# A change to a kernel

A Trainium2 kernel in raw Bass. Each change is traced through the code before it is run; then its result is given, and at the end why.

## The inputs

From the reference program:

~~~python
D_MODEL = 1024
BATCH = 1
SEQ = 256
DEPTH = 2
N_A_LAYERS = (DEPTH + 1) // 2
N_B_LAYERS = DEPTH // 2
N_DENSE = (DEPTH + 1) // 2
N_MOE = DEPTH // 2
MLA_HEADS = 8
QK_NOPE = 128
QK_ROPE = 64
V_HEAD = 128
Q_LORA = 384
KV_LORA = 256
ROPE_THETA = 10000.0
Q_BLOCK = 128
SWA_HEADS = 16
SWA_KV_HEADS = 2
SWA_HEAD_DIM = 64
WINDOW = 128
BLOCK = 128
REL_BUCKETS = 32
REL_MAX_DIST = 128
D_FF = 2816
N_EXPERTS = 8
TOP_K = 2
D_FF_EXPERT = 3584
EPS = 1e-6
NEG_INF = -1e30
kernel_name = "yoco_mla_swa_sink_t5_moe_trunk"
_drawn_inputs = setup_inputs
def setup_inputs(seed: int = 0) -> dict:
    key = jax.random.key(seed)
    ks = iter(jax.random.split(key, 40))
    f32 = jnp.float32
    def w(shape, fan_in):
        return jax.random.normal(next(ks), shape, f32) * (fan_in ** -0.5)
    def gain(shape):
        return 1.0 + 0.1 * jax.random.normal(next(ks), shape, f32)
    def small(shape, s=0.02):
        return s * jax.random.normal(next(ks), shape, f32)
    x = jax.random.normal(next(ks), (BATCH, SEQ, D_MODEL), f32)
    offset = jax.random.randint(next(ks), (BATCH, 1), 0, 1024, dtype=jnp.int32)
    positions = (offset + jnp.arange(SEQ, dtype=jnp.int32)[None, :]).astype(jnp.int32)
    kvw = SWA_KV_HEADS * SWA_HEAD_DIM
    return {
        "x": x,
        "positions": positions,
        "mla_w_in": w((N_A_LAYERS, D_MODEL, Q_LORA + KV_LORA + QK_ROPE), D_MODEL),
        "mla_g_q": gain((N_A_LAYERS, Q_LORA)),
        "mla_g_kv": gain((N_A_LAYERS, KV_LORA)),
        "mla_w_uq": w((N_A_LAYERS, Q_LORA, MLA_HEADS * (QK_NOPE + QK_ROPE)), Q_LORA),
        "mla_w_ukv": w((N_A_LAYERS, KV_LORA, MLA_HEADS * (QK_NOPE + V_HEAD)), KV_LORA),
        "mla_w_o": w((N_A_LAYERS, MLA_HEADS * V_HEAD, D_MODEL), MLA_HEADS * V_HEAD),
        "kv_g": gain((D_MODEL,)),
        "kv_w": w((D_MODEL, 2 * kvw), D_MODEL),
        "kv_b": small((2 * kvw,)),
        "swa_w_q": w((N_B_LAYERS, D_MODEL, SWA_HEADS * SWA_HEAD_DIM), D_MODEL),
        "swa_b_q": small((N_B_LAYERS, SWA_HEADS * SWA_HEAD_DIM)),
        "swa_sinks": small((N_B_LAYERS, SWA_HEADS), 0.5),
        "swa_w_o": w((N_B_LAYERS, SWA_HEADS * SWA_HEAD_DIM, D_MODEL), SWA_HEADS * SWA_HEAD_DIM),
        "swa_b_o": small((N_B_LAYERS, D_MODEL)),
        "rel_bias": small((REL_BUCKETS, SWA_HEADS), 0.5),
        "g_attn": gain((DEPTH, D_MODEL)),
        "g_ffn": gain((DEPTH, D_MODEL)),
        "ffn_w_gate": w((N_DENSE, D_MODEL, D_FF), D_MODEL),
        "ffn_w_up": w((N_DENSE, D_MODEL, D_FF), D_MODEL),
        "ffn_w_down": w((N_DENSE, D_FF, D_MODEL), D_FF),
        "moe_w_router": w((N_MOE, D_MODEL, N_EXPERTS), D_MODEL),
        "moe_w_gate": w((N_MOE, N_EXPERTS, D_MODEL, D_FF_EXPERT), D_MODEL),
        "moe_w_up": w((N_MOE, N_EXPERTS, D_MODEL, D_FF_EXPERT), D_MODEL),
        "moe_w_down": w((N_MOE, N_EXPERTS, D_FF_EXPERT, D_MODEL), D_FF_EXPERT),
        "g_final": gain((D_MODEL,)),
    }
def setup_inputs(seed=0):
    import zlib
    import numpy as np
    out = dict(_drawn_inputs(seed))
    spreads = {}
    factors = {'swa_b_q': 5.837, 'swa_sinks': 7.107}
    for name, (base, spread) in spreads.items():
        noise = np.random.default_rng([zlib.crc32(name.encode()), seed]).standard_normal(out[name].shape)
        drawn = base * np.exp(spread * noise) if base else spread * noise
        out[name] = __import__('jax').numpy.asarray(drawn.astype(out[name].dtype))
    for name, factor in factors.items():
        out[name] = (out[name] * factor).astype(out[name].dtype)
    return out
~~~

## The kernel

This version passes the check below. Parts that the changes do not touch are left out, as marked.

~~~python
from contextlib import ExitStack
import numpy as np
import concourse.bass as bass
from concourse import mybir
ALU = mybir.AluOpType
ACT = mybir.ActivationFunctionType
AX = mybir.AxisListType
F32 = mybir.dt.float32
F32R = mybir.dt.float32r
BF16 = mybir.dt.bfloat16
I32 = mybir.dt.int32
U32 = mybir.dt.uint32
P = 128
D = 1024
KD = D // P
S = 256
# ... lines 17 to 23 left out
AH, KVH, HD = 16, 2, 64
G = AH // KVH
SWA_SCALE = float(HD ** -0.5)
WINDOW = 128
BUCKETS = 32
DFF = 2816
# ... lines 30 to 36 stand in the diff
SWEEPS = -(-S // SLOTS)
ITEMS_MAX = NE * SWEEPS
# ... lines 39 to 44 stand in the diff
C_INV = C_THR + 1
C_MH = C_INV + HALF
C_N = C_MH + TT
# ... lines 48 to 75 left out
class Semaphores:
    def __init__(self, sem):
# ... lines 78 to 92 left out
        self.act_chain = sem("act_chain")
# ... lines 94 to 169 left out
        self.route_mask = sem("route_mask")
        self.gate_arg = sem("gate_arg")
# ... lines 172 to 182 stand in the diff
        self.y_ready_a = sem("y_ready_a")
        self.y_ready_v = sem("y_ready_v")
        self.y_last = sem("y_last")
        self.sel_ready = sem("sel_ready")
        self.gath_mm = sem("gath_mm")
        self.xgT_ready_a = sem("xgT_ready_a")
        self.xgT_ready_v = sem("xgT_ready_v")
        self.selg_ready = sem("selg_ready")
        self.sgt_mm = sem("sgt_mm")
        self.sgt_ready = sem("sgt_ready")
        self.scat_mm = sem("scat_mm")
        self.h_added = sem("h_added")
def build(nc, x, positions, w_in, g_q, g_kv, w_uq, w_ukv, w_o, kv_g, kv_w, kv_b, swa_w_q, swa_b_q,
          swa_sinks, swa_w_o, swa_b_o, rel_bias, g_attn, g_ffn, f_gate, f_up, f_down, w_router,
          e_gate, e_up, e_down, g_final, consts, out):
    with ExitStack() as ctx:
# ... lines 199 to 205 left out
        ps = ctx.enter_context(nc.psum_tensor("ps", [P, 8, 512], F32))
        s = Semaphores(lambda name: ctx.enter_context(nc.semaphore(name)))
        slot_landed = [s.slot0, s.slot1, s.slot2, s.slot3, s.slot4, s.slot5, s.slot6]
        ring = sb("ring", [P, RING, SLOT])
        h = sb("h", [P, TT, D])
        xn = sb("xn", [P, TT, D])
        xT = sb("xT", [P, KD, S])
        xT2 = sb("xT2", [P, KD, S])
        arena = sb("arena", [P, 12288])
# ... lines 215 to 230 left out
        ident = cst[:, C_ID:C_ID + P]
        def gcol(base, k):
            return vecT[:, base + k:base + k + 1]
        used = [0]
        def carve(n, pattern=None, **dims):
            v = arena[:, used[0]:used[0] + n]
            used[0] += n
            return v.rearrange(pattern, **dims) if pattern else v
# ... lines 239 to 257 left out
        used[0] = 2 * 6 * S
# ... lines 259 to 270 left out
        assert used[0] <= 12288
# ... lines 272 to 274 left out
        posk = sb("posk", [P, 96])
        tabs_h = sb("tabs_h", [P, 2, 64])
# ... lines 277 to 284 stand in the diff
        sv = carve(TT * P, "p (t n) -> p t n", t=TT)
        spT = carve(2 * 3 * P, "p (k n) -> p k n", k=2)
        grow = carve(D)
        assert used[0] <= BIAS0
        used[0] = BIAS0 + AH * 3 * P
        sstat = carve(8 * 2 * AH, "p (a b n) -> p a b n", a=8, b=2)
        soT = xT2
        bo_row = xn[:, 0, :]
        used[0] = 0
        sel = carve(TT * SLOTS, "p (t n) -> p t n", t=TT)
# ... lines 295 to 309 stand in the diff
        win, wuq, wukv, wo = (rows_of(w[0]) for w in (w_in, w_uq, w_ukv, w_o))
        fg, fu, fd = (rows_of(w[0]) for w in (f_gate, f_up, f_down))
        kvw, swq, swo = rows_of(kv_w), rows_of(swa_w_q[0]), rows_of(swa_w_o[0])
        stream = [
            ("win_q", win[:, :, 0:QL], KD, QL, s.latq_mm, 2),
            ("win_kv", win[:, :, QL:QL + KVL + ROPE], KD, KVL + ROPE, s.latkv_mm, 2),
# ... lines 316 to 331 left out
        NU = len(units)
# ... lines 333 to 336 left out
        def used_up(q):
            if units[q][0] == "d":
                return s.fdown_mm, 1 + max(n for n, d in enumerate(downs) if d[3] == q)
            return s.fgu_mm, sum(1 for u in units[:q + 1] if u[0] != "d")
# ... lines 341 to 352 left out
        def ffn_piece(kind, c):
            name, n, last = "f%s%d" % (kind, c), f_cols(c), units_of(kind, c)[-1]
# ... lines 355 to 362 left out
        stream += [
            ("kvw", kvw, KD, 256, s.sv_mm, 2),
            ("wq0", swq[:, 0:4, :], 4, D, s.sq_mm, 4),
            ("wq1", swq[:, 4:8, :], 4, D, s.sq_mm, 4),
            ("swo0", swo[:, :, 0:512], KD, 512, s.swo_mm, 4),
            ("swo1", swo[:, :, 512:1024], KD, 512, s.swo_mm, 4),
# ... lines 369 to 378 stand in the diff
            n = where[name]
            _, _, k, cols, _, _ = stream[n]
            return ring[:, slot_of[n], 0:k * cols].rearrange("p (k n) -> p k n", k=k)
        def weights_here(eng, name):
            n = where[name]
            eng.wait_ge(slot_landed[slot_of[n]], 16 * fill_of[n])
        def unit_of_weights(q):
            kind, c, k0, nk, cols = units[q]
# ... lines 387 to 410 stand in the diff
        def hidden_T_place(part, c, t):
            j0 = 0 if c < FCH - 1 else 4
            return part[:, j0:j0 + f_cols(c) // P, t * P:(t + 1) * P]
        def hidden_T_rows(part, c):
            j0 = 0 if c < FCH - 1 else 4
            return part[:, j0:j0 + f_cols(c) // P, :]
        def hidden_T_bank(c, t):
            c0 = 0 if c < FCH - 1 else t * f_cols(c)
# ... lines 419 to 423 left out
        def _(sp):
            for t, landed in enumerate((s.x_loaded0, s.x_loaded1)):
                sp.dma_start(h[:, t, :], x[0, t * P:(t + 1) * P, :]).then_inc(landed, 16)
# ... lines 427 to 438 left out
            sp.dma_start(cst[:], consts).then_inc(s.consts_loaded, 16)
            for dst, src in loads:
                sp.dma_start(dst, src, allow_slow_non_contiguous=dst.dtype == I32).then_inc(s.smalls_loaded, 16)
            for n, (name, src, k, cols, _, _) in enumerate(stream):
                old = earlier_fill(n, slot_of[n])
# ... lines 444 to 474 stand in the diff
            sp.wait_ge(s.counts_ready, 1)
            items = sp.value_load(n_items[0:1, 0:1], min_val=NE, max_val=ITEMS_MAX)
            for sweep in range(1, SWEEPS):
                with sp.If(items > sweep * NE):
                    with sp.Fori(0, NE) as e:
# ... lines 480 to 482 left out
            sp.wait_ge(s.out_stored, 32)
        @block.gpsimd
        def _(pool):
# ... lines 486 to 495 left out
            def rstd(dst, src, n=1):
                done[0] += 1
                pool.wait_ge(s.ms_ready, done[0])
                nc.gpsimd.tensor_tensor(stat[:, dst:dst + n], stat[:, src:src + n], cst[:, C_MH:C_MH + n], ALU.pow).then_inc(s.rstd_ready, 1)
# ... lines 500 to 504 left out
            for dst, src in more:
                pool.dma_start(dst, src).then_inc(s.biasrows_loaded, 16)
# ... lines 507 to 517 left out
            pool.dma_start(bo_row, swa_b_o[0:1, :].to_broadcast([P, D])).then_inc(s.rel_loaded, 16)
            pool.dma_start(grow, g_ffn[1:2, :].to_broadcast([P, D])).then_inc(s.rel_loaded, 16)
            pool.wait_ge(s.rel_loaded, 16 * 10)
            pool.wait_ge(s.xn_ready, 6)
            for t in range(TT):
                nc.gpsimd.tensor_tensor(h[:, t, :], h[:, t, :], bo_row, ALU.add).then_inc(s.bo_added, 1)
# ... lines 524 to 532 stand in the diff
            def squares(t):
                act.activation(xn[:, t, :], h[:, t, :], ACT.Square, accum_out=stat[:, t:t + 1]).then_inc(s.ssq_ready, 1)
# ... lines 535 to 539 left out
            act.copy(vecT[:], ps[:, 0, 0:V_N]).then_inc(s.vecT_ready, 1)
# ... lines 541 to 549 left out
            for u in range(8):
                if u == 2:
# ... lines 552 to 555 left out
                    act.copy(krT, ps[:, 1, 0:S]).then_inc(s.krT_ready, 1)
                act.wait_ge(s.qk_mm, u + 1)
                dst = qT if u < 4 else kT
                act.copy(dst[:, 2 * (u % 4):2 * (u % 4) + 2, :], ps[:, QK_BANK[u], :].rearrange("p (k n) -> p k n", k=2)).then_inc(s.qk_ready, 1)
            for n in range(4):
                t, half = n // 2, n % 2
                act.wait_ge(s.ukv_v_mm, n + 1)
                act.copy(v_rows[:, t, half * 512:(half + 1) * 512], ps[:, n, :]).then_inc(s.v_ready, 1)
# ... lines 564 to 590 left out
            for q in range(2, NU + 2):
                if q < NU:
                    w_hi_part(q)
                kind, c = units[q - 2][:2]
# ... lines 595 to 627 left out
            def spT_evac(i):
# ... lines 629 to 631 left out
                act.copy(spT[:, i % 2, :], ps[:, i % 2, 0:3 * P]).then_inc(s.spT_ready, 1)
            def swa_out(i):
                g, v = i // 2, i % 2
                part = 64 * (g % 2)
                act.wait_ge(s.spv_mm, i + 1)
                act.copy(soT[part:part + 64, 4 * v + g // 2, :], ps[part:part + 64, 6 + i % 2, 0:S]).then_inc(s.soT_ready, 1)
# ... lines 638 to 659 left out
            for t in range(TT):
                act.wait_ge(s.h_attn1, 2 * t + 2)
# ... lines 662 to 708 stand in the diff
                    act_item(i, False)
                with act.Else():
                    act_item(i, True)
            for t in range(TT):
                act.wait_ge(s.h_added, items * 4 + (2 * t + 3))
                act.activation(xT[:].rearrange("p k n -> p (k n)")[:, t * D:(t + 1) * D], h[:, t, :], ACT.Square,
                               accum_out=stat[:, t:t + 1]).then_inc(s.ssq_ready, 1)
            orow = out[0].rearrange("(t p) d -> t p d", p=P)
            for t in range(TT):
                act.wait_ge(s.xn_ready, 9 + t)
                act.dma_start(orow[t], xn[:, t, :]).then_inc(s.out_stored, 16)
        @block.tensor
        def _(pe):
# ... lines 722 to 728 left out
            pe.transpose(ps[:, 0, 0:V_N], vecs[:], ident[0:V_N, 0:V_N]).then_inc(s.vecT_mm, 1)
# ... lines 730 to 788 left out
            for n in range(4):
                t, half = n // 2, n % 2
# ... lines 791 to 800 left out
            def scores(i):
                b, part = i % 4, 64 * (i % 2)
# ... lines 803 to 859 left out
            def gu_passes(q, t):
                kind, c, k0, nk, cols = units[q]
# ... lines 862 to 864 left out
            def gu_unit(q):
                kind, c, k0, _, _ = units[q]
# ... lines 867 to 954 left out
            def sq_products(u):
# ... lines 956 to 959 left out
                for j in range(2):
                    g = 2 * u + j
                    for k in range(KD):
                        for v in range(KVH):
                            c0 = (v * G + g) * HD
# ... lines 965 to 967 left out
            def sscores(i):
# ... lines 969 to 973 left out
                b, part = 2 + i % 3, 64 * v
# ... lines 975 to 985 left out
            def spv(i):
# ... lines 987 to 990 left out
                part = 64 * (g % 2)
# ... lines 992 to 1004 left out
            def swo_product(n, tiles, first, last):
                t, half = n // 2, n % 2
# ... lines 1007 to 1055 left out
            pe.matmul(ps[:, 1, 8:16], tri, m1, start=False, stop=True)
            pe.matmul(ps[:, 1, 16:24], ones, m0, start=True, stop=False)
            pe.matmul(ps[:, 1, 16:24], ones, m1, start=False, stop=True).then_inc(s.route_cum_mm, 1)
# ... lines 1059 to 1065 stand in the diff
                thirds = [slots[:, 32 * j:32 * j + 32] for j in range(3)]
                for j in range(3):
                    pe.matmul(ps[32 * j:32 * j + 32, bank, :], thirds[j], left, start=first, stop=last)
                pe.matmul(ps[SLOTS:P, bank, :], thirds[2], right, start=first, stop=last)
                for j, cols in ((0, 0), (1, 0), (0, LASTQ), (1, LASTQ)):
# ... lines 1071 to 1104 stand in the diff
                pe.wait_ge(s.selg_ready, i * 2 + 3)
# ... lines 1106 to 1164 stand in the diff
            def link(ins):
                chain[0] += 1
                ins.then_inc(s.dve_chain, 1)
                dve.wait_ge(s.dve_chain, chain[0])
            squares, norms = [0], [0]
            def mean_squares(dst, src, width, n=1, tiles=1):
# ... lines 1171 to 1173 left out
                dve.tensor_scalar(stat[:, dst:dst + n], stat[:, src:src + n], 1.0 / width, EPS, ALU.mult, ALU.add).then_inc(s.ms_ready, 1)
            def norm_rows(t, gain=None):
                mean_squares(2 + t, t, D)
                dve.wait_ge(s.rstd_ready, norms[0])
                if gain is None:
                    dve.tensor_scalar(xn[:, t, :], h[:, t, :], stat[:, 4 + t:5 + t], None, ALU.mult).then_inc(s.xn_ready, 1)
                else:
                    dve.scalar_tensor_tensor(out=xn[:, t, :], in0=h[:, t, :], scalar=stat[:, 4 + t:5 + t], in1=gain,
                                             op0=ALU.mult, op1=ALU.mult).then_inc(s.xn_ready, 1)
            def evac_xT(n, t, off, dst, gain):
                dve.wait_ge(s.xT_mm, 2 * n + t + 1)
                for b in range(2):
                    src = ps[:, off + 2 * t + b, :].rearrange("p (k n) -> p k n", k=4)
                    o = dst[:, 4 * b:4 * b + 4, t * P:(t + 1) * P]
                    if gain is None:
                        dve.tensor_copy(o, src).then_inc(s.xT_ready, 1)
                    else:
                        g = vecT[:, gain + 4 * b:gain + 4 * b + 4].unsqueeze(2).to_broadcast([P, 4, P])
                        dve.tensor_tensor(o, src, g, ALU.mult).then_inc(s.xT_ready, 1)
# ... lines 1193 to 1295 left out
            def add_out(n, mm, done, bank=(0, 1, 2, 3)):
                t, half = n // 2, n % 2
# ... lines 1298 to 1307 left out
            def evac_xT_split(t):
                dve.wait_ge(s.xT_mm, 2 + t + 1)
                for b in range(2):
                    src = ps[:, 4 + 2 * t + b, :].rearrange("p (k n) -> p k n", k=4)
                    g = vecT[:, V_GF0 + 4 * b:V_GF0 + 4 * b + 4].unsqueeze(2).to_broadcast([P, 4, P])
                    dve.tensor_tensor(x_gained(t, b), src, g, ALU.mult).then_inc(s.xg_ready, 1)
                for b in range(2):
                    part = (slice(None), slice(4 * b, 4 * b + 4), slice(t * P, (t + 1) * P))
# ... lines 1316 to 1334 left out
            def bias_out(r):
                dve.wait_ge(s.bias_mm, r + 1)
                for dst, c0, nj, m, n in ((bias1, 0, 2, C_WIN, S), (bias0, 128, 1, C_WIN + P, P)):
                    src = ps[:, 7, c0:c0 + nj * 64].rearrange("p (j k h) -> p j k h", j=nj, k=4)
# ... lines 1339 to 1355 left out
            def ffn_add(n):
                c, t, half, _ = downs[n]
# ... lines 1358 to 1458 left out
            for w in range(SWEEPS):
                link(dve.tensor_scalar(slots[:, :, w * NE:(w + 1) * NE], cum, -1.0 - w * SLOTS, None, ALU.add))
                if w == 0:
                    for q in (s.sel_ready, s.selg_ready, s.hh_ready, s.y_ready_v, s.xgT_ready_v, s.h_added):
                        dve.sem_inc(q, 1)
                    for t in range(TT):
                        dve.tensor_scalar(sel[:, t, :], cst[:, C_IOTA:C_IOTA + SLOTS], slots[:, t, 0:1], None, ALU.is_equal).then_inc(s.sel_ready, 1)
# ... lines 1466 to 1471 left out
            for w in range(SWEEPS):
                wide_w = dve.tensor_scalar(wide[:, w * NE:(w + 1) * NE], counts, w * SLOTS + NARROW + 0.5, None, ALU.is_ge)
                if w < SWEEPS - 1:
                    link(wide_w)
# ... lines 1476 to 1482 stand in the diff
            link(dve.tensor_tensor(z[:, :, 4:5], z[:, :, 1:2], z[:, :, 3:4], ALU.mult))
            link(dve.tensor_tensor(g1, o1, z[:, :, 3:4].to_broadcast([P, TT, NE]), ALU.mult))
            link(dve.tensor_tensor(o2, o2, z[:, :, 4:5].to_broadcast([P, TT, NE]), ALU.mult))
# ... lines 1486 to 1488 left out
            items = dve.value_load(n_items[0:1, 0:1], min_val=NE, max_val=ITEMS_MAX)
            def add_rows(i, j):
                t, half = j // 2, j % 2
                dve.wait_ge(s.scat_mm, i * 4 + (j + 2))
                hv = h[:, t, half * 512:(half + 1) * 512]
                dve.tensor_tensor(hv, hv, ps[:, SCATTER_BANK[j], :], ALU.add).then_inc(s.h_added, 1)
            def dve_item(i, narrow):
                for j in range(4):
                    add_rows(i, j)
                dve.wait_ge(s.sgt_mm, i + 1)
                for t in range(TT):
                    dve.tensor_scalar(selg[:, t, :], iota, slots[:, t, bass.ds(i, 1)], gates[:, t, bass.ds(i, 1)], ALU.is_equal, ALU.mult).then_inc(s.selg_ready, 1)
# ... lines 1501 to 1524 stand in the diff
                    dve_item(i, False)
                with dve.Else():
                    dve_item(i, True)
            for j in range(4):
                add_rows(items, j)
# ... lines 1530 to 1550 left out
~~~

## The check

Each version is built for the chip and then run in the instruction-level simulator with its race detector on. The run must end, and the outputs must be finite and agree with the reference within bounds. A version can fail by a data race, a semaphore race, a deadlock, NaN or inf, wrong values, a read of memory that it has not written, or a refusal by the build. The simulator fills memory that was never written with NaN and refuses most reads of bytes that still belong to an earlier tile. The race detector takes semaphore waits and drains, with what follows from them, as order. Queue order serves between TensorE's matmuls and transposes, except in the row-tile case below; on another engine it does not order a compute instruction's write after an earlier compute instruction's read, whatever the distance. It also counts as data races, when nothing orders them, two engines on one PSUM bank and 32-partition quadrant, reads included; two matmuls from different row tiles of one tiling mode into one bank and quadrant; and two Pool instructions in which different Q7 cores both read or both write the same 16 partitions, the cores being counted from each operand's start partition. A wait on an engine's compute instruction covers its earlier compute instructions. Most reads of SBUF or PSUM bytes last written under another tensor's name are refused, padding included.

## Change 1, to the kernel above

~~~diff
--- before.py
+++ after.py
@@ -30,7 +30,10 @@
 FC = 512
 FCH = (DFF + FC - 1) // FC
 NE, DFE = 8, 3584
-ECH = DFE // FC
+HALF_F = DFE // 2
+CH = HALF_F // 4
+TILES = HALF_F // P
+GROUPS = ((0, 5), (5, 10), (10, TILES))
 SLOTS = 96
 NARROW = 64
 REST = SLOTS - NARROW
@@ -39,6 +42,9 @@
 LASTQ = 256
 RING = 7
 SLOT = 4096
+PIECE = HALF_F
+LAPS = 16
+FIRST_AT = 12
 C_ID, C_TRI, C_ONE, C_MLA, C_WIN, C_IOTA = 0, 128, 256, 384, 768, 1024
 C_E8 = C_IOTA + SLOTS
 C_THR = C_E8 + NE
@@ -172,11 +178,12 @@
         self.gate_exp = sem("gate_exp")
         self.route_cum_mm = sem("route_cum_mm")
         self.counts_ready = sem("counts_ready")
+        self.piece_landed = [sem("piece_landed%d" % n) for n in range(LAPS)]
         self.ahead_loaded = sem("ahead_loaded")
+        self.gu_read = sem("gu_read")
         self.gu_mm = sem("gu_mm")
         self.sg_ready = sem("sg_ready")
         self.hh_ready = sem("hh_ready")
-        self.hh_first = sem("hh_first")
         self.tr_mm = sem("tr_mm")
         self.hhT_ready = sem("hhT_ready")
         self.down_mm = sem("down_mm")
@@ -277,8 +284,10 @@
         tabs = sb("tabs", [P, 64])
         tab_parts = sb("tab_parts", [P, 3, 64], BF16)
         used[0] = 0
-        SCATTER_BANK = (7, 5, 6, 2)
+        SCATTER_BANK = (6, 7, 6, 7)
         SWO_BANK = (5, 3, 0, 1)
+        T_BANK = ((6, 7, 6), (0, 1, 2))
+        GATHER_BANK, DOWN_BANK = 4, 6
         Q_BANK = (0, 5, 5, 5)
         sqT = carve(G * S, "p (k n) -> p k n", k=G)
         skT = carve(S)
@@ -295,15 +304,14 @@
         selg = carve(TT * SLOTS, "p (t n) -> p t n", t=TT)
         sgt = carve(TT * P, "p (t n) -> p t n", t=TT)
         xgT = carve(KD * SLOTS, "p (k n) -> p k n", k=KD)
-        hh = carve(2 * FC, "p (a n) -> p a n", a=2)
-        sg = carve(2 * FC, "p (a n) -> p a n", a=2)
-        upl = carve(2 * FC, "p (a n) -> p a n", a=2)
-        hhT = carve(2 * 4 * SLOTS, "p (a j n) -> p a j n", a=2, j=4)
+        hh = carve(HALF_F)
+        sg = carve(2 * CH, "p (a n) -> p a n", a=2)
+        hhT = carve(2 * TILES * SLOTS, "p (a j n) -> p a j n", a=2, j=TILES)
         ysb = carve(D)
         gfin = xT2[:].rearrange("p k n -> p (k n)")[:, 0:D]
-        AHEAD = RING
-        ahead = arena[:, 12288 - SLOT:12288]
-        assert used[0] <= 12288 - SLOT
+        AHEAD = (LAPS, LAPS + 1)
+        ahead = arena[:, 12288 - 2 * PIECE:12288].rearrange("p (a n) -> p a n", a=2)
+        assert used[0] <= 12288 - 2 * PIECE
         BIAS_ROUNDS = S // 8
         def rows_of(w):
             return w.rearrange("(k p) n -> p k n", p=P)
@@ -369,10 +377,8 @@
         ]
         DENSE = len(stream)
         where = {t[0]: n for n, t in enumerate(stream)}
-        slot_of = [5, 6] + [n % 5 for n in range(DENSE - 2)]
+        slot_of = [5, 6] + [(n - (DENSE - 2)) % 5 for n in range(DENSE - 2)]
         fill_of = [sum(1 for m in range(n + 1) if slot_of[m] == slot_of[n]) for n in range(DENSE)]
-        expert_slots = [5, 6] + [slot_of[n] for n in range(DENSE - 5, DENSE)]
-        assert sorted(expert_slots) == list(range(RING))
         def earlier_fill(n, slot):
             return max([m for m in range(n) if slot_of[m] == slot], default=None)
         def w_of(name):
@@ -387,24 +393,30 @@
             w = w_of("f%s%d" % (kind, c))
             w = w[:, :, k0 * cols:(k0 + 1) * cols] if kind == "d" else w[:, k0:k0 + nk, :]
             return [w] + [v[:, q % 2, 0:nk * cols].rearrange("p (k n) -> p k n", k=nk) for v in (w_hi, w_lo)]
-        pieces = [("g", 0), ("u", 0), ("g", 1), ("u", 1)]
-        for c in range(2, ECH):
-            pieces += [("g", c), ("u", c), ("d", c - 2)]
-        pieces += [("d", ECH - 2), ("d", ECH - 1)]
+        pieces = [(kind, half, k) for half in range(2) for k in range(KD) for kind in "gu"]
+        pieces += [("d", half, part) for half in range(2) for part in range(8)]
         NP = len(pieces)
-        assert NP % RING == 0
+        assert NP % LAPS == 0
         ppos = {p_: m for m, p_ in enumerate(pieces)}
-        dense_fills = [slot_of.count(sl) for sl in range(RING)]
-        def piece_here(eng, i, kind, c):
-            m = ppos[(kind, c)]
-            sl = expert_slots[m % RING]
-            eng.wait_ge(slot_landed[sl], i * (16 * NP // RING) + 16 * (dense_fills[sl] + m // RING + 1))
-        def piece(kind, c):
-            sl = expert_slots[ppos[(kind, c)] % RING]
-            return ring[:, sl, :].rearrange("p (k n) -> p k n", k=4 if kind == "d" else KD)
+        whole = ring[:].rearrange("p a n -> p (a n)")
+        def place(m):
+            return PIECE * ((FIRST_AT + m) % LAPS)
+        def dense_under(m):
+            return range(place(m) // SLOT, (place(m) + PIECE - 1) // SLOT + 1)
+        def piece_here(eng, i, m):
+            eng.wait_ge(s.piece_landed[m % LAPS], i * (16 * NP // LAPS) + 16 * (m // LAPS + 1))
+        def piece(m):
+            return whole[:, place(m):place(m) + PIECE]
+        def down_row(r):
+            c0 = (place(2 * LAPS) + D * r) % (LAPS * PIECE)
+            return whole[:, c0:c0 + D]
+        def down_pieces(r):
+            return range(2 * LAPS + D * r // PIECE, 2 * LAPS + (D * r + D - 1) // PIECE + 1)
+        def last_down_row(m):
+            return (PIECE * (m + 1 - 2 * LAPS) - 1) // D
         eg = e_gate[0].rearrange("e (k p) f -> p e k f", p=P)
         eu = e_up[0].rearrange("e (k p) f -> p e k f", p=P)
-        ed = e_down[0].rearrange("e (k p) n -> p e k n", p=P)
+        ed = e_down[0].rearrange("e (a p j) n -> p e a (j n)", a=2, p=P)
         def x_gained(t, b):
             v = (fsg if t == 0 else fhh)[:, b, :]
             return v.rearrange("p (k n) -> p k n", k=4)
@@ -444,31 +456,39 @@
                 if old is not None:
                     sp.wait_ge(stream[old][4], stream[old][5])
                 sp.dma_start(w_of(name), src).then_inc(slot_landed[slot_of[n]], 16)
+            def piece_of_expert(m, expert):
+                kind, half, part = pieces[m]
+                if kind == "d":
+                    return ed[:, expert, half, part * PIECE:(part + 1) * PIECE]
+                return (eg if kind == "g" else eu)[:, expert, part, half * HALF_F:(half + 1) * HALF_F]
+            def room_for(i, m, first):
+                if m < LAPS:
+                    if not first:
+                        sp.wait_ge(s.down_mm, i * (2 * TILES) + (last_down_row(m + 2 * LAPS) + 2 - 2 * TILES))
+                        return
+                    for sl in dense_under(m):
+                        if sl >= 5:
+                            sp.wait_ge(*used_up(NU - 1))
+                        else:
+                            sp.wait_ge(*stream[earlier_fill(DENSE, sl)][4:6])
+                    return
+                kind, half, k = pieces[m - LAPS]
+                if kind == "u":
+                    return
+                if k < KD - 1:
+                    sp.wait_ge(s.gu_read, i * (2 * KD - 2) + (half * (KD - 1) + k + 2))
+                else:
+                    sp.wait_ge(s.gu_mm, i * 8 + (4 * half + 5))
             def load_item(i, expert, first):
-                for m, (kind, c) in enumerate(pieces):
-                    if first and m == RING - 2:
+                for m in range(NP):
+                    if first and m == 10:
                         sp.wait_ge(s.spT_mm, AH)
-                        k0, c0 = pieces[AHEAD]
-                        assert k0 == "g"
-                        sp.dma_start(ahead.rearrange("p (k n) -> p k n", k=KD),
-                                     eg[:, expert, :, c0 * FC:(c0 + 1) * FC]).then_inc(s.ahead_loaded, 16)
-                    if first and m == AHEAD:
+                        for n, ma in enumerate(AHEAD):
+                            sp.dma_start(ahead[:, n, :], piece_of_expert(ma, expert)).then_inc(s.ahead_loaded, 16)
+                    if first and m in AHEAD:
                         continue
-                    if m < RING:
-                        if first:
-                            old = earlier_fill(DENSE, expert_slots[m])
-                            sp.wait_ge(*(stream[old][4:6] if m >= 2 else used_up(NU - 1)))
-                        else:
-                            k0, c0 = pieces[m - RING + NP]
-                            sp.wait_ge(s.down_mm if k0 == "d" else s.gu_mm, i * ECH + (c0 + 2 - ECH))
-                    else:
-                        k0, c0 = pieces[m - RING]
-                        sp.wait_ge(s.down_mm if k0 == "d" else s.gu_mm, i * ECH + (c0 + 2))
-                    if kind == "d":
-                        src = ed[:, expert, 4 * c:4 * c + 4, :]
-                    else:
-                        src = (eg if kind == "g" else eu)[:, expert, :, c * FC:(c + 1) * FC]
-                    sp.dma_start(piece(kind, c), src).then_inc(slot_landed[expert_slots[m % RING]], 16)
+                    room_for(i, m, first)
+                    sp.dma_start(piece(m), piece_of_expert(m, expert)).then_inc(s.piece_landed[m % LAPS], 16)
             load_item(0, 0, True)
             with sp.Fori(1, NE) as i:
                 load_item(i, i, False)
@@ -524,9 +544,10 @@
             rstd_rows()
             pool.wait_ge(s.swo_mm, 4)
             pool.dma_start(gfin, g_final.rearrange("(a n) -> a n", a=1).to_broadcast([P, D])).then_inc(s.rel_loaded, 16)
-            pool.wait_ge(s.ahead_loaded, 16)
-            pool.wait_ge(s.gu_mm, 2)
-            nc.gpsimd.tensor_copy(ring[:, expert_slots[AHEAD % RING], :], ahead).then_inc(slot_landed[expert_slots[AHEAD % RING]], 16)
+            pool.wait_ge(s.ahead_loaded, 32)
+            pool.wait_ge(s.gu_read, 2)
+            for n, m in enumerate(AHEAD):
+                nc.gpsimd.tensor_copy(piece(m), ahead[:, n, :]).then_inc(s.piece_landed[m % LAPS], 16)
             rstd_rows()
         @block.scalar
         def _(act):
@@ -662,47 +683,46 @@
                 squares(t)
             act.wait_ge(s.gate_arg, 1)
             act.activation(rt[:, :, 49:50], rt[:, :, 48:49], ACT.Exp).then_inc(s.gate_exp, 1)
-            def silu_and_last(i, c, narrow):
-                a = c % 2
-                act.wait_ge(s.gu_mm, i * ECH + (c + 2))
-                act.wait_ge(s.hh_ready, i * (2 * ECH) + (2 * max(c - 1, 0) + 1))
+            def silu_part(i, n, narrow):
+                c, a = n % 4, n % 2
+                act.wait_ge(s.gu_mm, i * 8 + (n + 2))
+                act.wait_ge(s.hh_ready, i * 8 + max(n - 1, 0) + 1)
                 if narrow:
-                    act.activation(sg[0:NARROW, a, :], ps[0:NARROW, 2 * a, :], ACT.Silu).then_inc(s.sg_ready, 1)
-                    act.copy(upl[0:NARROW, a, :], ps[64:64 + NARROW, 2 * a + 1, :]).then_inc(s.sg_ready, 3)
+                    act.activation(sg[0:NARROW, a, :], ps[64:64 + NARROW, c, 0:CH], ACT.Silu).then_inc(s.sg_ready, 2)
                     return
-                act.activation(sg[0:SLOTS, a, :], ps[0:SLOTS, 2 * a, :], ACT.Silu).then_inc(s.sg_ready, 1)
-                act.copy(upl[0:NARROW, a, LASTQ:FC], ps[64:64 + NARROW, 2 * a + 1, 0:LASTQ]).then_inc(s.sg_ready, 1)
-                act.copy(upl[NARROW:SLOTS, a, :], ps[SLOTS:P, 2 * a, :]).then_inc(s.sg_ready, 2)
-            def hhT_evac(i, c, narrow):
-                act.wait_ge(s.tr_mm, i * ECH + (c + 2))
-                act.wait_ge(s.down_mm, i * ECH + (max(c - 1, 0) + 1))
+                q = 64 * (c % 2)
+                act.activation(sg[0:64, a, :], ps[q:q + 64, 4 + c // 2, 0:CH], ACT.Silu).then_inc(s.sg_ready, 1)
+                act.activation(sg[64:SLOTS, a, :], ps[SLOTS:P, c, 0:CH], ACT.Silu).then_inc(s.sg_ready, 1)
+            def hhT_evac(i, half, n, narrow):
+                act.wait_ge(s.tr_mm, i * 6 + (3 * half + n + 2))
                 m = NARROW if narrow else SLOTS
-                act.copy(hhT[:, c % 2, :, 0:m], ps[:, 4, 0:4 * SLOTS].rearrange("p (j n) -> p j n", j=4)[:, :, 0:m]).then_inc(s.hhT_ready, 1)
+                j0, j1 = GROUPS[n]
+                src = ps[:, T_BANK[half][n], 0:(j1 - j0) * SLOTS].rearrange("p (j n) -> p j n", j=j1 - j0)
+                act.copy(hhT[:, half, j0:j1, 0:m], src[:, :, 0:m]).then_inc(s.hhT_ready, 1)
             act.sem_inc(s.sg_ready, 1)
             act.sem_inc(s.hhT_ready, 1)
             act.sem_inc(s.y_ready_a, 1)
             act.sem_inc(s.sgt_ready, 1)
             act.wait_ge(s.gath_mm, 2)
-            act.copy(xgT[:, 4:8, :].rearrange("p k n -> p (k n)"), ps[:, 3, 0:4 * SLOTS]).then_inc(s.xgT_ready_a, 2)
+            act.copy(xgT[:, 4:8, :].rearrange("p k n -> p (k n)"), ps[:, GATHER_BANK + 1, 0:4 * SLOTS]).then_inc(s.xgT_ready_a, 2)
             act.wait_ge(s.counts_ready, 1)
             items = act.value_load(n_items[0:1, 0:1], min_val=NE, max_val=ITEMS_MAX)
             def act_item(i, narrow):
-                for c in range(ECH):
-                    silu_and_last(i, c, narrow)
-                    if c == 4:
-                        act.wait_ge(s.sgt_mm, i + 2)
-                        act.copy(sgt[0:SLOTS].rearrange("p t n -> p (t n)"), ps[0:SLOTS, 7, 0:S]).then_inc(s.sgt_ready, 1)
-                    if c >= 1:
-                        hhT_evac(i, c - 1, narrow)
+                act.wait_ge(s.sgt_mm, i + 2)
+                act.copy(sgt[0:SLOTS].rearrange("p t n -> p (t n)"), ps[0:SLOTS, 7, 0:S]).then_inc(s.sgt_ready, 1)
+                for half in range(2):
+                    for c in range(4):
+                        silu_part(i, 4 * half + c, narrow)
+                    for n in range(3):
+                        hhT_evac(i, half, n, narrow)
                 act.wait_ge(s.gath_mm, i + 3)
-                act.copy(xgT[:, 4:8, :].rearrange("p k n -> p (k n)"), ps[:, 3, 0:4 * SLOTS]).then_inc(s.xgT_ready_a, 1)
-                hhT_evac(i, ECH - 1, narrow)
-                act.wait_ge(s.down_mm, i * ECH + (ECH + 1))
+                act.copy(xgT[:, 4:8, :].rearrange("p k n -> p (k n)"), ps[:, GATHER_BANK + 1, 0:4 * SLOTS]).then_inc(s.xgT_ready_a, 1)
+                act.wait_ge(s.down_mm, i * (2 * TILES) + (2 * TILES + 1))
                 if narrow:
-                    act.copy(ysb[0:NARROW, 0:512], ps[0:NARROW, 5, :]).then_inc(s.y_ready_a, 1)
+                    act.copy(ysb[0:NARROW, 0:512], ps[0:NARROW, DOWN_BANK, :]).then_inc(s.y_ready_a, 1)
                     return
-                act.copy(ysb[NARROW:SLOTS, 512:1024], ps[SLOTS:P, 5, :]).then_inc(s.act_chain, 1)
-                act.copy(ysb[0:SLOTS, 0:512], ps[0:SLOTS, 5, :]).then_inc(s.y_ready_a, 1)
+                act.copy(ysb[NARROW:SLOTS, 512:1024], ps[SLOTS:P, DOWN_BANK, :]).then_inc(s.act_chain, 1)
+                act.copy(ysb[0:SLOTS, 0:512], ps[0:SLOTS, DOWN_BANK, :]).then_inc(s.y_ready_a, 1)
             with act.Fori(0, items) as i:
                 many = act.value_load(wide[0:1, bass.ds(i, 1)], min_val=0, max_val=1)
                 with act.If(many > 0):
@@ -1059,7 +1079,7 @@
             def gather():
                 for k in range(KD):
                     for t in range(TT):
-                        mm = pe.matmul(ps[:, 2 + k // 4, (k % 4) * SLOTS:(k % 4 + 1) * SLOTS], xn[:, t, k * P:(k + 1) * P], sel[:, t, :],
+                        mm = pe.matmul(ps[:, GATHER_BANK + k // 4, (k % 4) * SLOTS:(k % 4 + 1) * SLOTS], xn[:, t, k * P:(k + 1) * P], sel[:, t, :],
                                        start=(t == 0), stop=(t == TT - 1))
                 mm.then_inc(s.gath_mm, 1)
             def wide_step(bank, slots, left, right, first, last):
@@ -1071,34 +1091,57 @@
                     q = 32 * j + cols // 4
                     mm = pe.matmul(ps[q:q + 32, bank + 1, 0:LASTQ], thirds[j], right[:, cols:cols + LASTQ], start=first, stop=last)
                 return mm
-            def products(i, c, narrow):
-                a = c % 2
-                piece_here(pe, i, "g", c)
-                piece_here(pe, i, "u", c)
-                if c == 0:
-                    pe.wait_ge(s.xgT_ready_a, i + 2)
-                    pe.wait_ge(s.xgT_ready_v, i + 2)
-                if c == 1:
-                    pe.wait_ge(s.h_added, i * 4 + 5)
+            def wide_products(i, half, k, lhs, wg, wu):
+                thirds = [lhs[:, 32 * j:32 * j + 32] for j in range(3)]
+                first, last = k == 0, k == KD - 1
+                def gates_of(c):
+                    for e in range(2):
+                        for j in range(2):
+                            q = 64 * e + 32 * j
+                            pe.matmul(ps[q:q + 32, 4 + c // 2, 0:CH], thirds[j], wg[:, (c + e) * CH:(c + e + 1) * CH], start=first, stop=last)
+                def ups_of(c):
+                    for j in range(3):
+                        pe.matmul(ps[32 * j:32 * j + 32, c, 0:CH], thirds[j], wu[:, c * CH:(c + 1) * CH], start=first, stop=last)
+                    mm = pe.matmul(ps[SLOTS:P, c, 0:CH], thirds[2], wg[:, c * CH:(c + 1) * CH], start=first, stop=last)
+                    if last:
+                        mm.then_inc(s.gu_mm, 1)
+                    return mm
+                for c in (0, 2):
+                    if first and half == 1:
+                        pe.wait_ge(s.hh_ready, i * 8 + (c + 3))
+                    gates_of(c)
+                    ups_of(c)
+                    mm = ups_of(c + 1)
+                return mm
+            def narrow_products(i, half, k, lhs, wg, wu):
+                for c in range(4):
+                    if k == 0 and half == 1:
+                        pe.wait_ge(s.hh_ready, i * 8 + (c + 2))
+                    cols = slice(c * CH, (c + 1) * CH)
+                    pe.matmul(ps[0:NARROW, c, 0:CH], lhs, wu[:, cols], start=(k == 0), stop=(k == KD - 1))
+                    mm = pe.matmul(ps[64:64 + NARROW, c, 0:CH], lhs, wg[:, cols], start=(k == 0), stop=(k == KD - 1))
+                    if k == KD - 1:
+                        mm.then_inc(s.gu_mm, 1)
+                return mm
+            def products(i, half, k, narrow):
+                mg, mu = ppos[("g", half, k)], ppos[("u", half, k)]
+                piece_here(pe, i, mg)
+                piece_here(pe, i, mu)
+                if narrow:
+                    mm = narrow_products(i, half, k, xgT[:, k, 0:NARROW], piece(mg), piece(mu))
                 else:
-                    pe.wait_ge(s.hh_ready, i * (2 * ECH) + (2 * max(c - 1, 0) + 1))
-                wg, wu = piece("g", c), piece("u", c)
-                for k in range(KD):
-                    if narrow:
-                        lhs = xgT[:, k, 0:NARROW]
-                        pe.matmul(ps[0:NARROW, 2 * a, :], lhs, wg[:, k, :], start=(k == 0), stop=(k == KD - 1))
-                        mm = pe.matmul(ps[64:64 + NARROW, 2 * a + 1, :], lhs, wu[:, k, :], start=(k == 0), stop=(k == KD - 1))
-                        continue
-                    mm = wide_step(2 * a, xgT[:, k, :], wg[:, k, :], wu[:, k, :], k == 0, k == KD - 1)
-                mm.then_inc(s.gu_mm, 1)
-            def scatter(i):
-                pe.wait_ge(s.y_ready_a, i + 1)
-                pe.wait_ge(s.y_ready_v, i + 1)
-                pe.wait_ge(s.sgt_ready, i + 1)
-                for j in range(4):
-                    t, half = j // 2, j % 2
-                    if j == 3:
-                        pe.wait_ge(s.xgT_ready_v, i + 2)
+                    mm = wide_products(i, half, k, xgT[:, k, :], piece(mg), piece(mu))
+                if k < KD - 1:
+                    mm.then_inc(s.gu_read, 1)
+            def scatter(i, t):
+                if t == 0:
+                    pe.wait_ge(s.y_ready_a, i + 1)
+                    pe.wait_ge(s.y_ready_v, i + 1)
+                    pe.wait_ge(s.sgt_ready, i + 1)
+                for half in range(2):
+                    j = 2 * t + half
+                    if t == 1:
+                        pe.wait_ge(s.h_added, i * 4 + (half + 2))
                     pe.matmul(ps[:, SCATTER_BANK[j], :], sgt[0:SLOTS, t, :], ysb[0:SLOTS, half * 512:(half + 1) * 512],
                               start=True, stop=True).then_inc(s.scat_mm, 1)
             def scatter_T(i):
@@ -1106,59 +1149,72 @@
                 pe.wait_ge(s.h_added, i * 4 + 5)
                 pe.transpose(ps[0:SLOTS, 7, 0:P], selg[:, 0, :], ident)
                 pe.transpose(ps[0:SLOTS, 7, P:2 * P], selg[:, 1, :], ident).then_inc(s.sgt_mm, 1)
-            def hidden_T(i, c):
-                pe.wait_ge(s.hh_ready, i * (2 * ECH) + (2 * c + 3))
-                pe.wait_ge(s.hhT_ready, i * ECH + (c + 1))
-                for j in range(4):
-                    mm = pe.transpose(ps[:, 4, j * SLOTS:(j + 1) * SLOTS], hh[0:SLOTS, c % 2, j * P:(j + 1) * P], ident[0:SLOTS, 0:SLOTS])
+            def hidden_T(i, half, n, narrow):
+                if n == 0:
+                    pe.wait_ge(s.hh_ready, i * 8 + (4 * half + 5))
+                if half == 0 and n == 1:
+                    pe.wait_ge(s.sgt_ready, i + 2)
+                if half == 0 and n == 2:
+                    pe.wait_ge(s.hhT_ready, i * 6 + 2)
+                j0, j1 = GROUPS[n]
+                for j in range(j0, j1):
+                    m = NARROW if narrow and j > j0 else SLOTS
+                    c0 = (j - j0) * SLOTS
+                    mm = pe.transpose(ps[:, T_BANK[half][n], c0:c0 + m], hh[0:m, :].rearrange("m (p j) -> m j p", j=TILES)[:, j, :], ident[0:m, 0:m])
                 mm.then_inc(s.tr_mm, 1)
-            def down(i, c, narrow):
-                piece_here(pe, i, "d", c)
-                pe.wait_ge(s.hhT_ready, i * ECH + (c + 2))
-                if c == 0:
-                    pe.wait_ge(s.y_ready_a, i + 1)
-                    pe.wait_ge(s.y_ready_v, i + 1)
-                    pe.wait_ge(s.h_added, i * 4 + 4)
-                w = piece("d", c)
-                for j in range(4):
-                    if narrow:
-                        lhs = hhT[:, c % 2, j, 0:NARROW]
-                        first, last = c == 0 and j == 0, c == ECH - 1 and j == 3
-                        pe.matmul(ps[0:NARROW, 5, :], lhs, w[:, j, 0:512], start=first, stop=last)
-                        mm = pe.matmul(ps[64:64 + NARROW, 6, :], lhs, w[:, j, 512:1024], start=first, stop=last)
-                        continue
-                    mm = wide_step(5, hhT[:, c % 2, j, :], w[:, j, 0:512], w[:, j, 512:1024],
-                                   c == 0 and j == 0, c == ECH - 1 and j == 3)
+            def down(i, half, j, narrow):
+                r = half * TILES + j
+                for m in down_pieces(r):
+                    if r == 0 or m not in down_pieces(r - 1):
+                        piece_here(pe, i, m)
+                if r == 0:
+                    pe.wait_ge(s.hhT_ready, i * 6 + 4)
+                elif half == 1 and j in (0, 5, 10):
+                    pe.wait_ge(s.hhT_ready, i * 6 + (5 + j // 5))
+                w = down_row(r)
+                first, last = r == 0, r == 2 * TILES - 1
+                if narrow:
+                    lhs = hhT[:, half, j, 0:NARROW]
+                    pe.matmul(ps[0:NARROW, DOWN_BANK, :], lhs, w[:, 0:512], start=first, stop=last)
+                    mm = pe.matmul(ps[64:64 + NARROW, DOWN_BANK + 1, :], lhs, w[:, 512:1024], start=first, stop=last)
+                else:
+                    mm = wide_step(DOWN_BANK, hhT[:, half, j, :], w[:, 0:512], w[:, 512:1024], first, last)
                 mm.then_inc(s.down_mm, 1)
-            for q in (s.gu_mm, s.tr_mm, s.down_mm, s.gath_mm, s.sgt_mm, s.scat_mm):
+            for q in (s.gu_mm, s.gu_read, s.tr_mm, s.down_mm, s.gath_mm, s.sgt_mm, s.scat_mm):
                 pe.sem_inc(q, 1)
             pe.wait_ge(s.sel_ready, 3)
             gather()
             pe.wait_ge(s.counts_ready, 1)
             items = pe.value_load(n_items[0:1, 0:1], min_val=NE, max_val=ITEMS_MAX)
             def pe_item(i, narrow):
-                scatter(i)
-                for c in range(ECH):
-                    products(i, c, narrow)
-                    if c == 4:
+                for k in range(KD):
+                    products(i, 0, k, narrow)
+                    if k == 0:
+                        scatter(i, 0)
+                    if k == 2:
+                        scatter(i, 1)
+                    if k == 5:
                         scatter_T(i)
-                    if c >= 1:
-                        hidden_T(i, c - 1)
-                    if c >= 2:
-                        down(i, c - 2, narrow)
+                for k in range(KD):
+                    products(i, 1, k, narrow)
+                    if k < 3:
+                        hidden_T(i, 0, k, narrow)
+                for j in range(TILES):
+                    down(i, 0, j, narrow)
+                    if j in (4, 9, 13):
+                        hidden_T(i, 1, j // 5 if j < 13 else 2, narrow)
                 pe.wait_ge(s.sel_ready, i * 2 + 5)
-                pe.wait_ge(s.hh_ready, i * (2 * ECH) + (2 * (ECH - 1) + 1))
                 gather()
-                hidden_T(i, ECH - 1)
-                down(i, ECH - 2, narrow)
-                down(i, ECH - 1, narrow)
+                for j in range(TILES):
+                    down(i, 1, j, narrow)
             with nc.Fori(0, items, engines=[mybir.EngineType.PE], hint_back_edge=True) as i:
                 many = pe.value_load(wide[0:1, bass.ds(i, 1)], min_val=0, max_val=1)
                 with pe.If(many > 0):
                     pe_item(i, False)
                 with pe.Else():
                     pe_item(i, True)
-            scatter(items)
+            scatter(items, 0)
+            scatter(items, 1)
         @block.vector
         def _(dve):
             chain = [0]
@@ -1476,7 +1532,7 @@
             wide_w.then_inc(s.counts_ready, 1)
             dve.wait_ge(s.counts_ready, 1)
             dve.wait_ge(s.gath_mm, 2)
-            dve.tensor_copy(xgT[:, 0:4, :].rearrange("p k n -> p (k n)"), ps[:, 2, 0:4 * SLOTS]).then_inc(s.xgT_ready_v, 1)
+            dve.tensor_copy(xgT[:, 0:4, :].rearrange("p k n -> p (k n)"), ps[:, GATHER_BANK, 0:4 * SLOTS]).then_inc(s.xgT_ready_v, 1)
             dve.wait_ge(s.gate_exp, 1)
             link(dve.tensor_scalar(z[:, :, 2:3], z[:, :, 1:2], 1.0, None, ALU.add))
             link(dve.reciprocal(z[:, :, 3:4], z[:, :, 2:3]))
@@ -1501,24 +1557,20 @@
                 dve.wait_ge(s.gath_mm, i + 2)
                 for t in range(TT):
                     dve.tensor_scalar(sel[:, t, :], iota, slots[:, t, bass.ds(i + 1, 1)], None, ALU.is_equal).then_inc(s.sel_ready, 1)
-                for c in range(ECH):
-                    a = c % 2
-                    dve.wait_ge(s.sg_ready, i * (4 * ECH) + (4 * c + 5))
-                    dve.wait_ge(s.tr_mm, i * ECH + (max(c - 1, 0) + 1))
-                    if narrow:
-                        dve.tensor_tensor(hh[0:NARROW, a, :], sg[0:NARROW, a, :], upl[0:NARROW, a, :], ALU.mult).then_inc(s.hh_ready, 2)
-                    else:
-                        dve.tensor_tensor(hh[0:NARROW, a, 0:LASTQ], sg[0:NARROW, a, 0:LASTQ], ps[0:NARROW, 2 * a + 1, 0:LASTQ], ALU.mult).then_inc(s.hh_first, 1)
-                        dve.tensor_tensor(hh[0:NARROW, a, LASTQ:FC], sg[0:NARROW, a, LASTQ:FC], upl[0:NARROW, a, LASTQ:FC], ALU.mult).then_inc(s.hh_ready, 1)
-                        dve.tensor_tensor(hh[NARROW:SLOTS, a, :], sg[NARROW:SLOTS, a, :], upl[NARROW:SLOTS, a, :], ALU.mult).then_inc(s.hh_ready, 1)
+                for n in range(8):
+                    half, c, a = n // 4, n % 4, n % 2
+                    m = NARROW if narrow else SLOTS
+                    dve.wait_ge(s.sg_ready, i * 16 + (2 * n + 3))
+                    dve.wait_ge(s.tr_mm, i * 6 + (3 * half + 1))
+                    dve.tensor_tensor(hh[0:m, c * CH:(c + 1) * CH], sg[0:m, a, :], ps[0:m, c, 0:CH], ALU.mult).then_inc(s.hh_ready, 1)
                 dve.wait_ge(s.gath_mm, i + 3)
-                dve.tensor_copy(xgT[:, 0:4, :].rearrange("p k n -> p (k n)"), ps[:, 2, 0:4 * SLOTS]).then_inc(s.xgT_ready_v, 1)
-                dve.wait_ge(s.down_mm, i * ECH + (ECH + 1))
+                dve.tensor_copy(xgT[:, 0:4, :].rearrange("p k n -> p (k n)"), ps[:, GATHER_BANK, 0:4 * SLOTS]).then_inc(s.xgT_ready_v, 1)
+                dve.wait_ge(s.down_mm, i * (2 * TILES) + (2 * TILES + 1))
                 if narrow:
-                    dve.tensor_copy(ysb[0:NARROW, 512:1024], ps[64:64 + NARROW, 6, :]).then_inc(s.y_ready_v, 1)
+                    dve.tensor_copy(ysb[0:NARROW, 512:1024], ps[64:64 + NARROW, DOWN_BANK + 1, :]).then_inc(s.y_ready_v, 1)
                 else:
-                    dve.tensor_copy(ysb[0:NARROW, 512:768], ps[0:NARROW, 6, 0:LASTQ]).then_inc(s.y_last, 1)
-                    dve.tensor_copy(ysb[0:NARROW, 768:1024], ps[64:64 + NARROW, 6, 0:LASTQ]).then_inc(s.y_ready_v, 1)
+                    dve.tensor_copy(ysb[0:NARROW, 512:768], ps[0:NARROW, DOWN_BANK + 1, 0:LASTQ]).then_inc(s.y_last, 1)
+                    dve.tensor_copy(ysb[0:NARROW, 768:1024], ps[64:64 + NARROW, DOWN_BANK + 1, 0:LASTQ]).then_inc(s.y_ready_v, 1)
             with dve.Fori(0, items) as i:
                 many = dve.value_load(wide[0:1, bass.ds(i, 1)], min_val=0, max_val=1)
                 with dve.If(many > 0):
~~~

### Trace

1. Hunks in order.
- Constants: `CH` = 448, `TILES` = 14, `PIECE` = 1792, `LAPS` = 16, `FIRST_AT` = 12.
- Semaphores: 16 `piece_landed`, plus `gu_read`; `hh_first` goes.
- Banks: `SCATTER_BANK`, `T_BANK`, `GATHER_BANK` 4, `DOWN_BANK` 6.
- Arena: `hh`, `sg`, `hhT` resized, `upl` gone, `ahead` becomes two pieces.
- `slot_of` rotates; the expert stream becomes 48 pieces with `place`, `down_row`, `room_for`.
- Pool copies two ahead pieces after `gu_read`.
- ACT: `silu_part`, `hhT_evac` by group, `sgt` copy first.
- PE: gather banks, `wide_products`, `narrow_products`, `products`, `scatter(i, t)`, `hidden_T`, `down`, and the order in `pe_item`.
- DVE: `xgT` copy from bank 4, eight `hh` products, `ysb` copies from bank 7.

2. Arena space. 192 + 192 + 256 + 768 + 1792 + 896 + 2688 + 1024 = 7808 words, against 12288 - 3584 = 8704. The assert holds with 896 words over. `ahead` starts at 8704 where it used to start at 8192, so it lies inside its old range.

3. Does a down row straddle the ring's end? `place(32)` is 1792 * 12 = 21504, and 28672 - 21504 = 7168 = 7 * 1024, so row 7 starts exactly at 0. All 28 rows take 28672 words, the whole ring. The row numbering also agrees: `"e (a p j) n -> p e a (j n)"` puts hidden column p*14+j of a half in block j, and `hidden_T` takes `"m (p j) -> m j p"`. Layout sound.

4. Ring reuse. For m = 16, `room_for` would wait on `gu_read` 2, which is the seed 1 plus `products(0, 0, 0)`. Pool's copy of pieces 16 and 17 waits on the same value. For m = 30, the k = 7 pair of half 0, the wait is `gu_mm` 5, reached after four chunks. For "u" pieces the "g" wait just before on SP serves. For later items `m < LAPS` waits on `down_mm` at the last row touching m + 32: m = 0 gives row 1, value i*28 - 25, that is, two rows into the preceding item. Settled.

5. Dense hand-over. The last five dense fills now sit in slots 0 to 4 and the first two streams in 5 and 6. Piece 0 lies in slot 5 and piece 1 spans 5 and 6; both wait on `used_up(NU - 1)`. Pieces 0 and 1 can therefore land once the dense FFN is over, long before routing.

6. Wide chunk banks. Gates of chunk c+e go to bank 4 + c//2, quadrants from 64e; the last 32 slots go to `ps[SLOTS:P, c, ...]`; ups go to quadrants 0 to 2 of bank c. ACT reads `q = 64 * (c % 2)` of that gate bank and quadrant 3 of bank c, while DVE reads quadrants 0 to 2 of bank c. No shared quadrant. For half 1, c = 0 waits `hh_ready` i*8+3 (n = 0 and 1 done, hence their silus) and c = 2 waits i*8+5. These waits protect the second half. For half 0 there is no wait at all here, so banks 4 and 5, which are also the gather's, need another guard.

7. What guards half 0 after the gather? In the old code `products` had, at c == 0:
`pe.wait_ge(s.xgT_ready_a, i + 2)` and `pe.wait_ge(s.xgT_ready_v, i + 2)`. Both lines are removed. The other PE wait, `pe.wait_ge(s.xgT_ready_v, i + 2)` in the old `scatter`, is removed too. The new `products` waits only with `piece_here(pe, i, mg)` and `piece_here(pe, i, mu)`. `wide_products` and `narrow_products` wait on `hh_ready` only under `half == 1`. So `xgT_ready_a` and `xgT_ready_v` are still incremented, but no printed PE line of the new version waits on them.

8. Could another wait carry that order for i = 0? PE runs `pe.wait_ge(s.sel_ready, 3)`, `gather()`, `pe.wait_ge(s.counts_ready, 1)`, the loads of `items` and `many`, then `products(0, 0, 0)`. `counts_ready` is incremented by `wide_w`, which DVE issues before `dve.wait_ge(s.gath_mm, 2)` and the `dve.tensor_copy(xgT[:, 0:4, :]...` that follows, so it covers nothing later. ACT's copy into `xgT[:, 4:8, :]` also waits only on `gath_mm`. The piece waits are for `piece_landed[0]` and `[1]` at 16, met by SP transfers whose waits concern the dense FFN (step 5). The first matmul reads `xgT[:, 0, ...]` as its slots operand with no path from DVE's write.
PE may be reading while the copy is still draining bank 4, or before it starts. The Trainium skill's overview page says engines run in parallel and are ordered only through semaphores. This is an unordered read after write in SBUF.

9. In a wide first item the same gap reaches PSUM. `gates_of(0)` writes `ps[q:q + 32, 4, 0:CH]` and `gates_of(2)` bank 5, while DVE reads bank 4 columns 0 to 383 and ACT reads bank 5. The skill's PSUM page says two engines on one bank and quadrant at once raise `PSUM_COLLISION`, and a write here can also destroy the gathered rows before they are copied. In a narrow item only banks 0 to 3 are written, so the SBUF race alone remains.

10. Later items. `gather()` in item i comes before the second half's `down` rows, and the waits after it are `hhT_ready` at j = 0, 5, 10 and pieces. ACT's final `hhT_evac` precedes its `xgT` copy, so `hhT_ready` i*6+7 does not cover that copy. `scatter(i + 1, 0)` waits on `y_ready_a` and `y_ready_v`, whose increments follow the `xgT` copies on their engines, but it is called after `products(i + 1, 0, 0)`. So k = 0 is uncovered in every item, and from k = 1 it is covered only after item 0: at i = 0 the `y_ready_a` seed is a `sem_inc` placed before the ACT copy. The finding holds at i = 0 and beyond.

11. Remaining places. Scatter: j = 2 into bank 6 waits `h_added` i*4+2, the add of j = 0; j = 3 waits i*4+3. `scatter_T` into bank 7 waits i*4+5. `hidden_T` half 0: n = 1 into bank 7 waits `sgt_ready` i+2, and n = 2 back into bank 6 waits `hhT_ready` i*6+2. `down` r = 0 waits i*6+4, all three groups out of 6 and 7. Those close. `sg` is double-buffered by `hh_ready` i*8 + n, also sound. In a narrow item the transpose at j0 reads rows 64 to 95 of `hh`, which `hhT_evac` never copies; those arena bytes appear to have been used by earlier attention buffers, with some writers left out.

12. Weighing. Counts and layouts agree, so a deadlock or a build refusal is not indicated. Stale `xgT` could also give wrong values, but the detector compares ordering and meets the unordered `xgT` access in the very first product of item 0 on any schedule. The forecast is a data race between the DVE or ACT `xgT` copies and PE's first products, with the bank 4 and 5 conflict beside it in wide items.

Verdict before the run: it fails with a data race (chance of passing: 4 in 100).

### Result

The version failed with a data race.

~~~text
RaceCondition: Single-core race (core 0)
READ(arena) without proper synchronization with prior op WRITE(arena) which is DVE instruction #541, but this READ is only synchronized with DVE instructions through #540.
Prior Instruction I-6164 : DVE TensorCopy wait:S[gath_mm]>=2 out=[dt.float32@arena_set+640:[[12288, 128], [1, 384]]] in=[dt.float32@ps_set+2048:[[4096, 128], [1, 384]]]  update:S[xgT_ready_v]++1
Current Instruction I-4792 :  PE Matmult wait:S[piece_landed1]>=R[PE_tmp_4788] out=[dt.float32@ps_set:[[4096, 64], [1, 448]]] in=[dt.float32@ring_set+23296:[[28672, 128], [1, 448]], dt.float32@arena_set+640:[[12288, 128], [1, 64]]] start_tensor_calc=True stop_tensor_calc=False tile_size=(128, 64) tile_position=(0, 0) 
~~~

## Trying a fix

Steps 7 and 8 found this: I-6164 is the DVE copy into `xgT[:, 0:4, :]`, I-4792 the narrow first product reading `xgT[:, 0, 0:NARROW]`, its only printed wait `piece_landed1`. The removed `xgT_ready_a` and `xgT_ready_v` waits must return before `products(i, 0, 0)`, covering steps 9 and 10 too.

~~~diff
--- before.py
+++ after.py
@@ -1128,4 +1128,7 @@
                 piece_here(pe, i, mg)
                 piece_here(pe, i, mu)
+                if half == 0 and k == 0:
+                    pe.wait_ge(s.xgT_ready_a, i + 2)
+                    pe.wait_ge(s.xgT_ready_v, i + 2)
                 if narrow:
                     mm = narrow_products(i, half, k, xgT[:, k, 0:NARROW], piece(mg), piece(mu))
~~~

DVE reaches 2 by its seed and first copy, ACT by its increment of 2; each item adds one to both, so `i + 2` names the copies for item i and protects `xgT` and banks 4 and 5. The copies need only a `gather()` already issued, so no cycle arises, and the next increments follow a later gather. The remaining risk is a second fault hidden by the first, in the left-out bank users before the first item or in the narrow transposes. Chance of passing: 84 in 100.

The patched version passed the check.

The run confirms that both restored waits close the race without deadlock; the patched version was not run on a chip. They cure the fault and leave the rest of the change in place. In a narrow item ACT's half of `xgT` is first read at k = 4, so the `xgT_ready_a` wait stands earlier than that item needs; a wide item needs it in the k = 0 product, which writes bank 5. The forecast's "The copies need only a `gather()` already issued" is too narrow: each copy also queues behind its engine's earlier waits. Within an item those waits lead, directly or through the other engine, to PE work issued before that gather, so no cycle arises. No run tested either wait alone.

## Why change 1 failed

The case is decided by an ordering rule: a read on one engine needs a semaphore path from the other engine's write. The Trainium skill's overview page states it, and the race detector enforces it. Before the change the two `c == 0` waits in the old `products` protected this read. A chip could be harmed too: in the failing version no semaphore holds PE back from stale `xgT` at k = 0.

The trace in hindsight. The forecast was right, and by the real cause. Steps 7 and 8 decided it.

Two details were false. Step 11 says `sg` is guarded by "`hh_ready` i*8 + n". The code waits `i * 8 + max(n - 1, 0) + 1`, which for n = 0 is i*8+1; the conclusion stands. Step 10 says that from k = 1 the read is covered only after item 0. In item 0 `scatter(0, 1)`, called after k = 2, waits for `h_added` 2, an add that DVE makes after its `xgT` copy, so k = 3 is ordered after that copy there too; k = 0 to 2 and the ACT half, read at k = 4 to 7, stay uncovered.

The message confirms the DVE half in a narrow item 0. The ACT half, the later items of step 10 and the wide PSUM conflict of step 9 were not run as failures; the restored waits cover all three.

Step 11's remark on rows 64 to 95 of `hh` rested on left-out lines. The patched version met no refusal there in the simulator, which says nothing of the chip.

To carry over. When a rewrite of a product loop reorganises its waits, list each semaphore whose wait was removed and confirm that some wait on the consuming engine still covers, directly or through another engine, the producer's write before the first read, here `xgT` before the k = 0 product. Do the same for the producer's reads of a buffer that the consumer then writes, here banks 4 and 5 in a wide item.
